# A change to a kernel

A Trainium2 kernel in raw Bass for eight cores. Each change is traced through the code before it is run; then its result is given, and at the end why.

## The inputs

From the reference program:

~~~python
D_MODEL = 1024
BATCH = 8
SEQ = 4096
DEPTH = 1
GRID_W = 64
CTX_LEN = 256
D_SSD = D_MODEL
SSD_HEADDIM = 64
SSD_HEADS = D_SSD // SSD_HEADDIM
SSD_GROUPS = 4
SSD_HEADS_PER_GROUP = SSD_HEADS // SSD_GROUPS
SSD_STATE = 128
CONV_W = 5
CHUNK = 128
CONV_DIM = D_SSD + 2 * SSD_GROUPS * SSD_STATE
D_FOURIER = D_MODEL // 2
FOURIER_GROUPS = 4
FOURIER_CH = D_FOURIER // FOURIER_GROUPS
D_MIX = D_SSD + D_FOURIER
D_PROJ = D_SSD + CONV_DIM + 2 * SSD_HEADS + D_FOURIER
N_EXPERT_GROUPS = 4
EXPERTS_PER_GROUP = 8
N_EXPERTS = N_EXPERT_GROUPS * EXPERTS_PER_GROUP
TOP_K_INNER = 2
D_EXPERT = D_MODEL // 2
EXPERT_BLOCK = 128
EPS = 1e-6
def setup_inputs(seed: int = 0) -> dict:
    key = jax.random.key(seed)
    ks = jax.random.split(key, 26)
    f32 = jnp.float32
    def nrm(k, shape, scale):
        return jax.random.normal(k, shape, f32) * scale
    def gain(k, shape):
        return 1.0 + 0.05 * jax.random.normal(k, shape, f32)
    dt0 = jnp.exp(jax.random.uniform(ks[10], (DEPTH, 2, SSD_HEADS), f32,
                                     math.log(1e-3), math.log(1e-1)))
    dt_bias = dt0 + jnp.log(-jnp.expm1(-dt0))
    a_log = jnp.log(jax.random.uniform(ks[11], (DEPTH, 2, SSD_HEADS), f32, 1.0, 16.0))
    return {
        'x': nrm(ks[0], (BATCH, SEQ, D_MODEL), 1.0),
        'c': nrm(ks[1], (BATCH, D_MODEL), 1.0),
        'ctx': nrm(ks[2], (BATCH, CTX_LEN, D_MODEL), 1.0),
        'c_ctx': nrm(ks[3], (D_MODEL,), 1.0),
        'w_mod': nrm(ks[4], (DEPTH, D_MODEL, 6 * D_MODEL), D_MODEL ** -0.5),
        'b_mod': nrm(ks[5], (DEPTH, 6 * D_MODEL), 0.02),
        'norm1': gain(ks[6], (DEPTH, D_MODEL)),
        'w_in': nrm(ks[7], (DEPTH, D_MODEL, D_PROJ), D_MODEL ** -0.5),
        'conv_w': nrm(ks[8], (DEPTH, CONV_W, CONV_DIM), CONV_W ** -0.5),
        'conv_b': nrm(ks[9], (DEPTH, CONV_DIM), 0.02),
        'dt_bias': dt_bias,
        'a_log': a_log,
        'd_skip': gain(ks[12], (DEPTH, SSD_HEADS)),
        'ssd_norm': gain(ks[13], (DEPTH, D_SSD)),
        'w_four': nrm(ks[14], (DEPTH, FOURIER_GROUPS, FOURIER_CH, FOURIER_CH), FOURIER_CH ** -0.5),
        'w_out': nrm(ks[15], (DEPTH, D_MIX, D_MODEL), D_MIX ** -0.5),
        'norm2': gain(ks[16], (DEPTH, D_MODEL)),
        'w_rg': nrm(ks[17], (DEPTH, D_MODEL, N_EXPERT_GROUPS), D_MODEL ** -0.5),
        'b_rg': nrm(ks[18], (DEPTH, N_EXPERT_GROUPS), 0.01),
        'w_re': nrm(ks[19], (DEPTH, N_EXPERT_GROUPS, D_MODEL, EXPERTS_PER_GROUP), D_MODEL ** -0.5),
        'b_re': nrm(ks[20], (DEPTH, N_EXPERT_GROUPS, EXPERTS_PER_GROUP), 0.01),
        'w_eg': nrm(ks[21], (DEPTH, N_EXPERTS, D_MODEL, D_EXPERT), D_MODEL ** -0.5),
        'w_eu': nrm(ks[22], (DEPTH, N_EXPERTS, D_MODEL, D_EXPERT), D_MODEL ** -0.5),
        'w_ed': nrm(ks[23], (DEPTH, N_EXPERTS, D_EXPERT, D_MODEL), D_EXPERT ** -0.5),
        'final_norm': gain(ks[24], (D_MODEL,)),
    }
~~~

## The kernel

This version passes the check below. Parts that the changes do not touch are left out, as marked.

~~~python
import contextlib
import numpy as np
import ml_dtypes
import concourse.bass as bass
import concourse.mybir as mybir
from concourse.bass_utils import run_bass_kernel_spmd
F32 = mybir.dt.float32
BF16 = mybir.dt.bfloat16
ALU = mybir.AluOpType
AF = mybir.ActivationFunctionType
AX = mybir.AxisListType
D = 1024
KC = 8
# ... lines 14 to 16 left out
NT = T // 128
# ... lines 18 to 20 left out
def _consts():
# ... lines 22 to 32 left out
    c["cs"] = np.concatenate([np.cos(ang), -np.sin(ang)], axis=1).astype(np.float32).astype(ml_dtypes.bfloat16)
    n = (128 * np.arange(32)[None, :] + k[:, None]).astype(np.int64)
    kk = (512 * np.arange(8)[:, None] + np.arange(512)[None, :]).astype(np.int64)
    m = (n[None, :, :, None] * kk[:, None, None, :]) % 4096
    a = (2.0 * np.pi / 4096.0) * m.astype(np.float64)
    tab = np.stack([np.cos(a), np.sin(a)], axis=3)
    c["dft_tab"] = np.ascontiguousarray(tab.astype(np.float32).astype(ml_dtypes.bfloat16))
    return c
_CONSTS = None
def _get_consts():
    global _CONSTS
# ... lines 44 to 51 stand in the diff
PP_N1, PP_BMOD, PP_N2, PP_SN = 0, 8, 56, 64
ORTHO = 1.0 / float(np.sqrt(4096.0 * 128.0))
def build():
    nc = bass.Bass("TRN2", target_bir_lowering=False)
    def din(name, shape, dt=F32):
        return nc.dram_tensor(name, list(shape), dt, kind="ExternalInput").ap()
    def dtmp(name, shape, dt):
        return nc.dram_tensor(name, list(shape), dt).ap()
    x_d = din("x", [T, D])
    ctx_d = din("ctx", [TC, D])
    cvec_d = din("cvec", [128, KC, 2])
# ... lines 63 to 66 left out
    w_in_d = din("w_in", [D, DPROJ])
    cpar_d = din("cpar", [128, 16, 6])
    rbig_d = din("rbig", [128, 6, D])
    rp_d = din("rp", [128, 128])
    masks_d = din("masks", [128, 5, 128])
    w_four_d = din("w_four", [4, 128, 128])
    w_out_d = din("w_out", [1536, D])
    wr_d = din("wr", [128, KC, 36])
    w_eg_d = din("w_eg", [32, 128, KC, 512])
    w_eu_d = din("w_eu", [32, 128, KC, 512])
# ... lines 77 to 83 stand in the diff
    four_s = dtmp("four_s", [4, 128, T], BF16)
    x1_s = dtmp("x1_s", [T, D], F32)
# ... lines 86 to 93 stand in the diff
    bt_s = dtmp("bt_s", [TA, 512], BF16)
    y_s = dtmp("y_s", [T, 1024], F32)
    yb_s = dtmp("yb_s", [T, 1024], F32)
    w_in_v = w_in_d.rearrange("(kc p) n -> p kc n", p=128)
    w_mod_v = w_mod_d.rearrange("(kc p) n -> p kc n", p=128)
    xs_v = xs_s.rearrange("(i p) c -> p i c", p=128)
# ... lines 100 to 107 stand in the diff
        return scope[0].enter_context(nc.sbuf_tensor("sb_" + name, list(shape), dt))
    def sem(name):
        return stk.enter_context(nc.semaphore(name))
    @contextlib.contextmanager
    def region():
        prev = scope[0]
        with contextlib.ExitStack() as inner:
            scope[0] = inner
            yield
        scope[0] = prev
    with stk, nc.Block() as block:
        banks = [stk.enter_context(nc.psum_tensor("ps_bank%d" % i, [128, 512], F32)) for i in range(8)]
        psm, pst, psA = banks[0], banks[1:3], banks[3:7]
        ident_f = sb("ident_f", [128, 128])
        ident_b = sb("ident_b", [128, 128], BF16)
# ... lines 123 to 137 left out
        with region():
# ... lines 139 to 168 left out
            with region():
# ... lines 170 to 173 left out
                cbm = [[sb("cbm%d_%d" % (c, i), [128, 128], BF16) for i in range(2)] for c in range(4)]
                Rb = [[sb("Rb%d_%d" % (c, i), [128, 512]) for i in range(2)] for c in range(4)]
                Eb = [sb("Eb%d" % c, [128, 512]) for c in range(4)]
                MTb = [[sb("MTb%d_%d" % (c, i), [128, 512], BF16) for i in range(2)] for c in range(4)]
                tmpb = [[sb("tmpb%d_%d" % (c, i), [128, 256]) for i in range(2)] for c in range(4)]
                yout = [[sb("yout%d_%d" % (c, i), [128, 256]) for i in range(2)] for c in range(4)]
                xdb = [[sb("xdb%d_%d" % (c, i), [128, 256], BF16) for i in range(2)] for c in range(4)]
                xddb = [[sb("xddb%d_%d" % (c, i), [128, 256], BF16) for i in range(2)] for c in range(4)]
                h32 = [sb("h32_%d" % c, [128, 256]) for c in range(4)]
                h16 = [sb("h16_%d" % c, [128, 256], BF16) for c in range(4)]
# ... lines 184 to 190 stand in the diff
            with region():
                wz = sb("wz", [128, KC, 1024], BF16)
# ... lines 193 to 226 left out
            Asum = sb("Asum", [128, NT * 32])
            rank = sb("rank", [128, NT, 32])
# ... lines 229 to 254 stand in the diff
            yb2 = [sb("yb2_%d" % i, [128, D]) for i in range(NF)]
            x1f = [sb("x1f%d" % i, [128, D]) for i in range(NF)]
# ... lines 257 to 272 left out
        def mod_sp(sp):
            sp.dma_start(out=ident_f[:, :], in_=ident_f_d[:, :]).then_inc(d_const, 16)
            sp.dma_start(out=ident_b[:, :], in_=ident_b_d[:, :]).then_inc(d_const, 16)
# ... lines 276 to 283 left out
        def mod_act(act):
            act.wait_ge(d_const, 64)
            act.activation(out=svec[:, :, :], in_=cvec[:, :, :], func=AF.Silu).then_inc(s_silu, 1)
# ... lines 287 to 290 left out
        def mod_pe(pe):
            pe.wait_ge(s_silu, 1)
            for blk in range(12):
                b = wm[blk % 2]
                pe.wait_ge(d_wm[blk % 2], 16 * (blk // 2 + 1))
                if blk >= 4:
# ... lines 297 to 300 left out
                    for kc in range(KC):
                        mm = pe.matmul(banks[1 + blk % 2][:, :], lhsT=svb[:, kc, :], rhs=b[:, kc, :], start=(kc == 0), stop=(kc == KC - 1))
                    mm.then_inc(s_modg, 1)
                for j in range(4):
                    cj = blk * 4 + j
                    for kc in range(KC):
                        mm = pe.matmul(psm[:, cj * 2:cj * 2 + 2], lhsT=b[:, kc, j * 128:(j + 1) * 128], rhs=svec[:, kc, :],
                                       start=(kc == 0), stop=(kc == KC - 1))
                mm.then_inc(s_modc, 1)
        def mod_dve(dve):
            dve.wait_ge(s_silu, 1)
            dve.wait_ge(s_svb, 1)
            dve.tensor_copy(out=svb[:, :, :], in_=svec[:, :, 0:1].to_broadcast([128, KC, 128])).then_inc(s_svb, 1)
            dve.wait_ge(d_rbig, 32)
            for blk in range(4, 12):
                gi, hb = GI[blk], blk % 2
                dve.wait_ge(s_modg, blk - 3)
                dve.tensor_tensor(out=g12[:, gi, hb * 512:(hb + 1) * 512], in0=banks[1 + hb][:, :],
                                  in1=rbig[:, gi, hb * 512:(hb + 1) * 512], op=ALU.add).then_inc(s_g12, 1)
            dve.wait_ge(s_modc, 12)
            dve.tensor_tensor(out=modT[:, :, :], in0=psm[:, 0:96].rearrange("p (c two) -> p c two", two=2),
                              in1=pp[:, PP_BMOD:PP_BMOD + 48].unsqueeze(2).to_broadcast([128, 48, 2]), op=ALU.add).then_inc(s_g12, 1)
            dve.wait_ge(s_g12, 9)
            dve.scalar_tensor_tensor(out=scA[:, :, :], in0=modT[:, 8:16, :], scalar=1.0,
                                     in1=pp[:, PP_N1:PP_N1 + 8].unsqueeze(2).to_broadcast([128, KC, 2]), op0=ALU.add, op1=ALU.mult)
            dve.scalar_tensor_tensor(out=g12[:, 3, :], in0=g12[:, 3, :], scalar=1.0, in1=rbig[:, 4, :], op0=ALU.add, op1=ALU.mult)
            dve.scalar_tensor_tensor(out=scB[:, :], in0=modT[:, 32:40, 0], scalar=1.0, in1=pp[:, PP_N2:PP_N2 + 8], op0=ALU.add, op1=ALU.mult)
        d_zero = sem("d_zero")
        d_x = [sem("d_x%d" % i) for i in range(3)]
        s_sq, s_rs, s_xn, s_ut_tr, s_utm, s_uT = sem("s_sq"), sem("s_rs"), sem("s_xn"), sem("s_ut_tr"), sem("s_utm"), sem("s_uT")
        def xsrc(i):
            return ctx_d[i * 128:(i + 1) * 128, :] if i < 2 else x_d[(i - 2) * 128:(i - 1) * 128, :]
        def norm1_sp(sp):
# ... lines 334 to 357 left out
        def norm1_pe(pe):
            for i in range(NTA):
                ptb = pst[i % 2][:, :].bitcast(BF16)
# ... lines 361 to 363 left out
                for kc in range(KC):
                    mm = pe.transpose(ptb[:, kc * 128:(kc + 1) * 128], xn[i % 2][:, kc * 128:(kc + 1) * 128], ident_b[:, :])
                mm.then_inc(s_ut_tr, 1)
        def norm1_dve(dve):
            dve.wait_ge(s_rs, 1)
            dve.reciprocal(out=rs[:, :], in_=rs[:, :]).then_inc(s_rs, 1)
            for i in range(NTA):
                which = 1 if i < 2 else 0
                dve.wait_ge(s_ut_tr, i + 1)
                if i >= 2:
                    dve.wait_ge(s_uT, i - 1)
# ... lines 375 to 381 stand in the diff
                pool.wait_ge(s_utm, i + 1)
                pool.tensor_tensor(out=uT[:, :, i * 128:(i + 1) * 128], in0=utmp[i % 2][:, :, :],
                                   in1=modT[:, 0:8, which:which + 1].to_broadcast([128, KC, 128]), op=ALU.add).then_inc(s_uT, 1)
# ... lines 385 to 389 left out
        d_cast = [sem("d_cast%d" % i) for i in range(4)]
        s_pre0, s_cmm, s_cev, s_tap, s_silu2 = sem("s_pre0"), sem("s_cmm"), sem("s_cev"), sem("s_tap"), sem("s_silu2")
# ... lines 392 to 398 stand in the diff
            for n in range(first, min(last, 96)):
                if n >= 4:
                    pool.wait_ge(d_cast[n % 4], 16 * (n // 4))
                pool.dma_start(out=cast_list[n][0], in_=cast_list[n][1]).then_inc(d_cast[n % 4], 16)
# ... lines 403 to 406 left out
        def conv_sp(sp):
# ... lines 408 to 410 left out
            for cc in range(16):
# ... lines 412 to 414 left out
                if cc < 12:
                    sp.wait_ge(s_ctk, 5 * cc + 5)
                    dst = xs_v[:, :, cc * 128:(cc + 1) * 128] if cc < 8 else bt_v[:, :, (cc - 8) * 128:(cc - 7) * 128]
                    sp.dma_start(out=dst, in_=tokb[:, :, :]).then_inc(d_tokb, 16)
# ... lines 419 to 435 left out
        def conv_pe(pe):
            for cc in range(16):
# ... lines 438 to 440 left out
                for tb in range(9):
# ... lines 442 to 445 left out
                    for kc in range(KC):
                        mm = pe.matmul(psA[g % 4][:, 0:n], lhsT=wb[:, kc, j * 128:(j + 1) * 128], rhs=uT[:, kc, tok0:tok0 + n],
                                       start=(kc == 0), stop=(kc == KC - 1))
                    mm.then_inc(s_cmm, 1)
                if cc < 12:
                    pe.wait_ge(s_silu2, 2 * cc + 2)
                    for gi in range(5):
# ... lines 453 to 455 left out
                        ptb = pst[q % 2][:, :].bitcast(BF16)
                        for i in range(8 * gi, min(8 * gi + 8, NTA)):
                            mm = pe.transpose(ptb[:, (i % 8) * 128:(i % 8 + 1) * 128], post[cc % 2][:, i * 128:(i + 1) * 128], ident_b[:, :])
# ... lines 459 to 461 left out
            for c3 in range(3):
                for i in range(16 * c3, min(16 * c3 + 16, NTA)):
                    for kc in range(KC):
                        mm = pe.matmul(psA[c3][:, (i % 16) * 32:(i % 16 + 1) * 32], lhsT=uT[:, kc, i * 128:(i + 1) * 128], rhs=wdt[:, kc, :],
# ... lines 466 to 476 left out
        def conv_act(act):
            act.wait_ge(s_pre0, 2)
            for cc in range(16):
# ... lines 480 to 482 left out
                for tb in range(9):
                    n, _, off = tb_span(tb)
# ... lines 485 to 555 left out
        def fproj_pe(pe):
            pe.wait_ge(d_wf, 16)
            for k in range(32):
# ... lines 559 to 562 left out
                for kc in range(KC):
                    mm = pe.matmul(psA[k % 4][:, :], lhsT=wf[:, kc, g * 128:(g + 1) * 128], rhs=uT[:, kc, tok0:tok0 + 512],
# ... lines 565 to 925 left out
        def out_pe(pe):
            pe.wait_ge(d_e2, 32)
            pe.wait_ge(d_e, 32)
            for n in range(NE):
# ... lines 930 to 947 left out
                for c in range(2):
# ... lines 949 to 951 left out
                    for kc in range(KC):
                        mm = pe.transpose(ptb[:, kc * 128:(kc + 1) * 128], yzb[c][:, kc * 128:(kc + 1) * 128], ident_b[:, :])
                    mm.then_inc(s_om[c], 1)
                for nb in range(2):
                    for c in range(2):
                        i = 2 * n + c
                        pe.wait_ge(s_ov[c], ov(n, V_CAT))
                        for k in range(12):
                            lh = catT[c][:, k, :] if k < 8 else four_sb[:, k - 8, i * 128:(i + 1) * 128]
                            mm = pe.matmul(banks[4 * c + 1 + nb][:, :], lhsT=lh, rhs=wout[:, k, nb * 512:(nb + 1) * 512], start=(k == 0), stop=(k == 11))
                        mm.then_inc(s_om[c], 1)
                for h2 in range(2):
                    for c in range(2):
                        pe.wait_ge(s_op[c], op_(n, P_H))
                        for k4 in range(4):
                            kc = 4 * h2 + k4
                            mm = pe.transpose(banks[4 * c + 1 + h2][:, k4 * 128:(k4 + 1) * 128], hn[c][:, kc * 128:(kc + 1) * 128], ident_f[:, :])
                        mm.then_inc(s_om[c], 1)
                for c in range(2):
                    pe.wait_ge(s_oa[c], oa(n, A_HT))
                    pe.wait_ge(s_ov[c], ov(n, V_HT))
                    for kc in range(KC):
                        mm = pe.matmul(banks[4 * c + 3][:, 0:36], lhsT=hT32[c][:, kc, :], rhs=wr[:, kc, :], start=(kc == 0), stop=(kc == KC - 1))
# ... lines 975 to 1058 left out
        s_rt = sem("s_rt")
# ... lines 1060 to 1069 left out
        def route_dve(dve):
# ... lines 1071 to 1083 left out
            dve.tensor_tensor(out=r_le[:, :, :, :], in0=lgall[:, :, 4:36].rearrange("p t (g x) -> p t g x", x=8),
                              in1=rp[:, 84:116].rearrange("p (g x) -> p g x", x=8).unsqueeze(1).to_broadcast([128, NT, 4, 8]), op=ALU.add).then_inc(s_rt, 1)
            dve.wait_ge(s_rt, 8)
            dve.tensor_tensor(out=r_le[:, :, :, :], in0=r_le[:, :, :, :], in1=r_oh[:, :, :].unsqueeze(3).to_broadcast([128, NT, 4, 8]), op=ALU.mult).then_inc(s_rt, 1)
            dve.wait_ge(s_rt, 9)
            dve.tensor_reduce(out=r_sel[:, :, :], in_=r_le[:, :, :, :].rearrange("p t g x -> p t x g"), axis=AX.X, op=ALU.add).then_inc(s_rt, 1)
            dve.wait_ge(s_rt, 10)
            dve.tensor_reduce(out=r_m1[:, :], in_=r_sel[:, :, :], axis=AX.X, op=ALU.max).then_inc(s_rt, 1)
            dve.wait_ge(s_rt, 11)
            dve.tensor_tensor(out=r_o1[:, :, :], in0=r_sel[:, :, :], in1=bc(r_m1[:, :], 8), op=ALU.is_equal).then_inc(s_rt, 1)
            dve.wait_ge(s_rt, 12)
            dve.scalar_tensor_tensor(out=r_s2[:, :, :], in0=r_o1[:, :, :], scalar=-1.0e30, in1=r_sel[:, :, :], op0=ALU.mult, op1=ALU.add).then_inc(s_rt, 1)
            dve.wait_ge(s_rt, 13)
            dve.tensor_reduce(out=r_m2[:, :], in_=r_s2[:, :, :], axis=AX.X, op=ALU.max).then_inc(s_rt, 1)
            dve.wait_ge(s_rt, 14)
            dve.tensor_tensor(out=r_o2[:, :, :], in0=r_s2[:, :, :], in1=bc(r_m2[:, :], 8), op=ALU.is_equal).then_inc(s_rt, 1)
            dve.tensor_tensor(out=r_e2[:, :], in0=r_m2[:, :], in1=r_m1[:, :], op=ALU.subtract).then_inc(s_rt, 1)
            dve.wait_ge(s_rt, 17)
            dve.tensor_scalar(out=gates[:, 0, :], in0=r_e2[:, :], scalar1=1.0, scalar2=None, op0=ALU.add).then_inc(s_rt, 1)
# ... lines 1103 to 1105 left out
            dve.tensor_tensor(out=gates[:, 0, :], in0=gates[:, 0, :], in1=r_sg[:, :], op=ALU.mult).then_inc(s_rt, 1)
            dve.wait_ge(s_rt, 20)
            dve.tensor_tensor(out=gates[:, 1, :], in0=gates[:, 0, :], in1=r_e2[:, :], op=ALU.mult).then_inc(s_rt, 1)
            for j, o in enumerate((r_o1, r_o2)):
                dve.tensor_tensor(out=gx(OH[j]), in0=o[:, :, :].unsqueeze(2).to_broadcast([128, NT, 4, 8]),
                                  in1=r_oh[:, :, :].unsqueeze(3).to_broadcast([128, NT, 4, 8]), op=ALU.mult).then_inc(s_rt, 1)
            dve.wait_ge(s_rt, 23)
            dve.tensor_tensor(out=Asum[:, :], in0=OH[0][:, :, :].rearrange("p t e -> p (t e)"), in1=OH[1][:, :, :].rearrange("p t e -> p (t e)"),
                              op=ALU.add).then_inc(s_rt, 1)
# ... lines 1115 to 1119 left out
            for ti in range(1, NT):
                dve.wait_ge(s_rt, 32 + ti)
                dve.tensor_tensor(out=PTb[:, ti, :], in0=PTb[:, ti - 1, :], in1=TTb[:, ti - 1, :], op=ALU.add).then_inc(s_rt, 1)
            dve.wait_ge(s_rt, 64)
# ... lines 1124 to 1131 stand in the diff
            for ex in range(1, 32):
                dve.wait_ge(s_rt, 68 + ex)
                dve.tensor_tensor(out=sblk[:, ex:ex + 1], in0=sblk[:, ex - 1:ex], in1=nblk[:, ex - 1:ex], op=ALU.add).then_inc(s_rt, 1)
            dve.wait_ge(s_rt, 100)
# ... lines 1136 to 1307 stand in the diff
        d_fnb, s_fv, s_fp, s_fa = sem("d_fnb"), sem("s_fv"), sem("s_fp"), sem("s_fa")
        def final_sp(sp):
# ... lines 1310 to 1322 left out
        def final_pool(pool):
            def gather(m):
                for j, t in enumerate((ya, yb2)):
                    pool.indirect_dma_start(out=t[m % NF][:, :], out_offset=None, in_=y_sorted[:, :],
                                            in_offset=bass.IndirectOffsetOnAxis(ap=sloti[:, j, m:m + 1], axis=0)).then_inc(d_ya[m % NF], 16)
            for m in range(NF - 1):
                gather(m)
            for i in range(NT):
# ... lines 1331 to 1337 left out
                pool.tensor_tensor(out=o1[:, :], in0=o1[:, :], in1=g12[:, 1, :], op=ALU.mult).then_inc(s_fp, 1)
                pool.wait_ge(s_fp, 2 * i + 1)
                pool.wait_ge(d_x1f[i % NF], 16 * (i // NF + 1))
                pool.tensor_tensor(out=o1[:, :], in0=o1[:, :], in1=x1f[i % NF][:, :], op=ALU.add).then_inc(s_fp, 1)
        def final_act(act):
            for i in range(NT):
                par = i % 2
                act.wait_ge(s_fp, 2 * i + 2)
                if i >= 2:
                    act.wait_ge(d_out[par], 16 * (i // 2))
# ... lines 1348 to 1352 left out
        def final_dve(dve):
            dve.wait_ge(d_fnb, 16)
            for i in range(NT):
                q, par = i % NF, i % 2
# ... lines 1357 to 1479 left out
def _prep_inputs(inputs, b):
# ... lines 1481 to 1517 left out
    wr = np.concatenate([g("w_rg")[0], g("w_re")[0].transpose(1, 0, 2).reshape(D, 32)], axis=1)
    m["wr"] = np.ascontiguousarray(wr.reshape(KC, 128, 36).transpose(1, 0, 2))
# ... lines 1520 to 1529 stand in the diff
    m["dft_tab"] = c["dft_tab"]
    m["rp"] = rp
    m["masks"] = np.ascontiguousarray(np.stack([c["m_le"], c["m_gt"], c["m_ge"], c["m_lt"], c["ones"]], axis=1))
    m["ident_f"] = c["ident_f"]
    m["ident_b"] = c["ident_b"]
    return m
def kernel(**inputs):
# ... lines 1537 to 1539 left out
    return np.stack([r["out"] for r in res.results], axis=0)
~~~

## The check

Each version is built for the chip and then run in the instruction-level simulator with its race detector on. The run must end, and the outputs must be finite and agree with the reference within bounds. A version can fail by a data race, a semaphore race, a deadlock, NaN or inf, wrong values, a read of memory that it has not written, or a refusal by the build. The simulator fills memory that was never written with NaN and refuses most reads of bytes that still belong to an earlier tile. The race detector takes semaphore waits and drains, with what follows from them, as order. Queue order serves between TensorE's matmuls and transposes, except in the row-tile case below; on another engine it does not order a compute instruction's write after an earlier compute instruction's read, whatever the distance. It also counts as data races, when nothing orders them, two engines on one PSUM bank and 32-partition quadrant, reads included; two matmuls from different row tiles of one tiling mode into one bank and quadrant; and two Pool instructions in which different Q7 cores both read or both write the same 16 partitions, the cores being counted from each operand's start partition. A wait on an engine's compute instruction covers its earlier compute instructions. Most reads of SBUF or PSUM bytes last written under another tensor's name are refused, padding included.

## Change 1, to the kernel above

~~~diff
--- before.py
+++ after.py
@@ -44,8 +44,11 @@
     if _CONSTS is None:
         _CONSTS = _consts()
     return _CONSTS
-BS = 512
-NB = 48
+BS = 128
+NB = 96
+NSTR = 4
+NPS = NB // NSTR
+SKIP = 8192.0
 NDT = NTA * 32
 I32 = mybir.dt.int32
 RP_DTB, RP_ALOG, RP_DSKIP = 0, 32, 64
@@ -77,7 +80,7 @@
     w_ed_d = din("w_ed", [32, 128, 4, D])
     cs_d = din("cs", [128, 256], BF16)
     dft_d = din("dft_tab", [8, 128, 32, 2, 512], BF16)
-    hc_d = din("hc", [128, 128])
+    hc_d = din("hc", [128, 136])
     zeros_d = din("zeros", [2048, D], BF16)
     out_d = nc.dram_tensor("out", [T, D], F32, kind="ExternalOutput").ap()
     f_s = dtmp("f_s", [4, 128, T], BF16)
@@ -86,8 +89,7 @@
     h_s = dtmp("h_s", [T, D], BF16)
     hs_sorted = dtmp("hs_sorted", [NB * BS, D], BF16)
     y_sorted = dtmp("y_sorted", [NB * BS, D], F32)
-    wgs = dtmp("wgs", [32 * 128, 4096], BF16)
-    wus = dtmp("wus", [32 * 128, 4096], BF16)
+    wgu = dtmp("wgu", [32 * 128, 8192], BF16)
     wds = dtmp("wds", [32 * 128, 4096], BF16)
     bc_s = dtmp("bc_s", [8, 128, TA], BF16)
     xs_s = dtmp("xs_s", [TA, 1024], BF16)
@@ -100,8 +102,6 @@
     bt_v = bt_s.rearrange("(i p) c -> p i c", p=128)
     four_v = four_s.rearrange("g p t -> p g t")
     y_v = [y_s.rearrange("(i p) c -> p i c", p=128), yb_s.rearrange("(i p) c -> p i c", p=128)]
-    hs_v = hs_sorted.rearrange("(b s p) d -> b p s d", s=4, p=128)
-    ys_v = y_sorted.rearrange("(b s p) d -> b p s d", s=4, p=128)
     stk = contextlib.ExitStack()
     scope = [stk]
     def sb(name, shape, dt=F32):
@@ -184,7 +184,7 @@
         gates = sb("gates", [128, 2, NT])
         sloti = sb("sloti", [128, 2, NT], I32)
         widx = sb("widx", [128, NB], I32)
-        hc = sb("hc", [128, 128])
+        hc = sb("hc", [128, 136])
         masksE = sb("masksE", [128, 2, 128])
         with region():
             lgall = sb("lgall", [128, NT, 36])
@@ -229,26 +229,26 @@
             TTb = sb("TTb", [128, NT, 32])
             PTb = sb("PTb", [128, NT, 32])
             cnt = sb("cnt", [128, 32])
-            cmpj = sb("cmpj", [128, 32, 16])
+            cmpj = sb("cmpj", [128, 32, 32])
             nblk = sb("nblk", [128, 32])
             sblk = sb("sblk", [128, 32])
             eblk = sb("eblk", [128, 32])
             cmpb = sb("cmpb", [128, NB, 32])
             ebf = sb("ebf", [128, NB])
+            same = sb("same", [128, NB])
             tmpr = sb("tmpr", [128, NT, 32])
             slotf = sb("slotf", [128, 2, NT])
-        NH = 4
+        NH, NY = 4, 4
         with region():
             hsb = [sb("hsb%d" % i, [128, D], BF16) for i in range(NH)]
-        with region():
-            Wg = [[sb("Wg%d_%d" % (c, i), [128, KC * 512], BF16) for i in range(2)] for c in range(2)]
-            Wu = [[sb("Wu%d_%d" % (c, i), [128, KC * 512], BF16) for i in range(2)] for c in range(2)]
-            Wd = [[sb("Wd%d_%d" % (c, i), [128, 4 * D], BF16) for i in range(2)] for c in range(2)]
-            hsblk = [[sb("hsblk%d_%d" % (c, i), [128, 4, D], BF16) for i in range(2)] for c in range(2)]
-            hTblk = [sb("hTblk%d" % c, [128, KC, BS], BF16) for c in range(2)]
-            actT = [sb("actT%d" % c, [128, 4, BS], BF16) for c in range(2)]
-            sgb = [[sb("sgb%d_%d" % (c, i), [128, 512]) for i in range(2)] for c in range(2)]
-            yblk = [[sb("yblk%d_%d" % (c, i), [128, D]) for i in range(2)] for c in range(2)]
+            Wgu = [sb("Wgu%d" % s, [128, 2 * KC * 512], BF16) for s in range(NSTR)]
+            Wd = [sb("Wd%d" % s, [128, 4 * D], BF16) for s in range(NSTR)]
+            hsblk = [sb("hsblk%d" % i, [128, D], BF16) for i in range(NH)]
+            hTb = [sb("hTx%d" % i, [128, KC, 128], BF16) for i in range(2)]
+            sgb = [sb("sgb%d" % i, [128, 512]) for i in range(2)]
+            actb = [sb("actb%d" % i, [128, 512], BF16) for i in range(2)]
+            actT = [sb("actT%d" % i, [128, 4, 128], BF16) for i in range(2)]
+            yblk = [sb("yblk%d" % i, [128, D]) for i in range(NY)]
         NF = 3
         with region():
             ya = [sb("ya%d" % i, [128, D]) for i in range(NF)]
@@ -375,7 +375,7 @@
                 dve.tensor_tensor(out=utmp[i % 2][:, :, :], in0=pst[i % 2][:, :].bitcast(BF16).rearrange("p (k t) -> p k t", k=KC),
                                   in1=scA[:, :, which:which + 1].to_broadcast([128, KC, 128]), op=ALU.mult).then_inc(s_utm, 1)
         def norm1_pool(pool):
-            for b in range(12):
+            for b in range(NB * BS // 2048):
                 pool.dma_start(out=hs_sorted[b * 2048:(b + 1) * 2048, :], in_=zeros_d[:, :]).then_inc(d_zero, 16)
             for i in range(NTA):
                 which = 1 if i < 2 else 0
@@ -392,7 +392,7 @@
         s_ctr, s_ctk, s_dtm, s_dtv, s_dta = sem("s_ctr"), sem("s_ctk"), sem("s_dtm"), sem("s_dtv"), sem("s_dta")
         CL = TA + 4
         cast_list = []
-        for src, dst in ((w_eg_d, wgs), (w_eu_d, wus), (w_ed_d, wds)):
+        for src, dst in ((w_eg_d, wgu[:, 0:4096]), (w_eu_d, wgu[:, 4096:8192]), (w_ed_d, wds)):
             for ex in range(32):
                 cast_list.append((dst[ex * 128:(ex + 1) * 128, :], src.rearrange("e p k f -> e p (k f)")[ex]))
         def cast_weights(pool, first, last):
@@ -1124,8 +1124,8 @@
             dve.tensor_tensor(out=cnt[:, :], in0=PTb[:, NT - 1, :], in1=TTb[:, NT - 1, :], op=ALU.add).then_inc(s_rt, 1)
             dve.tensor_tensor(out=rank[:, :, :], in0=rank[:, :, :], in1=PTb[:, :, :], op=ALU.add).then_inc(s_rt, 1)
             dve.wait_ge(s_rt, 65)
-            dve.tensor_tensor(out=cmpj[:, :, :], in0=cnt[:, :].unsqueeze(2).to_broadcast([128, 32, 16]),
-                              in1=hc[:, 0:16].unsqueeze(1).to_broadcast([128, 32, 16]), op=ALU.is_gt).then_inc(s_rt, 1)
+            dve.tensor_tensor(out=cmpj[:, :, :], in0=cnt[:, :].unsqueeze(2).to_broadcast([128, 32, 32]),
+                              in1=hc[:, 0:32].unsqueeze(1).to_broadcast([128, 32, 32]), op=ALU.is_gt).then_inc(s_rt, 1)
             dve.wait_ge(s_rt, 67)
             dve.tensor_reduce(out=nblk[:, :], in_=cmpj[:, :, :], axis=AX.X, op=ALU.add).then_inc(s_rt, 1)
             dve.memset(sblk[:, 0:1], 0.0).then_inc(s_rt, 1)
@@ -1136,172 +1136,196 @@
             dve.tensor_tensor(out=eblk[:, :], in0=sblk[:, :], in1=nblk[:, :], op=ALU.add).then_inc(s_rt, 1)
             dve.wait_ge(s_rt, 101)
             dve.tensor_tensor(out=cmpb[:, :, :], in0=eblk[:, :].unsqueeze(1).to_broadcast([128, NB, 32]),
-                              in1=hc[:, 16:16 + NB].unsqueeze(2).to_broadcast([128, NB, 32]), op=ALU.is_le).then_inc(s_rt, 1)
+                              in1=hc[:, 32:32 + NB].unsqueeze(2).to_broadcast([128, NB, 32]), op=ALU.is_le).then_inc(s_rt, 1)
             dve.wait_ge(s_rt, 102)
             dve.tensor_reduce(out=ebf[:, :], in_=cmpb[:, :, :], axis=AX.X, op=ALU.add).then_inc(s_rt, 1)
             dve.wait_ge(s_rt, 103)
             dve.tensor_scalar(out=ebf[:, :], in0=ebf[:, :], scalar1=31.0, scalar2=128.0, op0=ALU.min, op1=ALU.mult).then_inc(s_rt, 1)
             dve.wait_ge(s_rt, 104)
-            dve.tensor_tensor(out=ebf[:, :], in0=ebf[:, :], in1=hc[:, 80:81].to_broadcast([128, NB]), op=ALU.add).then_inc(s_rt, 1)
+            dve.tensor_tensor(out=same[:, 1:NB], in0=ebf[:, 1:NB], in1=ebf[:, 0:NB - 1], op=ALU.is_equal).then_inc(s_rt, 1)
             dve.wait_ge(s_rt, 105)
+            dve.memset(same[:, 0:NB:NPS], 0.0).then_inc(s_rt, 1)
+            dve.tensor_tensor(out=ebf[:, :], in0=ebf[:, :], in1=hc[:, 128:129].to_broadcast([128, NB]), op=ALU.add).then_inc(s_rt, 1)
+            dve.wait_ge(s_rt, 107)
+            dve.scalar_tensor_tensor(out=ebf[:, :], in0=same[:, :], scalar=SKIP, in1=ebf[:, :], op0=ALU.mult, op1=ALU.add).then_inc(s_rt, 1)
+            dve.wait_ge(s_rt, 108)
             dve.tensor_copy(out=widx[:, :], in_=ebf[:, :]).then_inc(s_rt, 1)
             dve.tensor_scalar(out=sblk[:, :], in0=sblk[:, :], scalar1=float(BS), scalar2=None, op0=ALU.mult).then_inc(s_rt, 1)
-            dve.wait_ge(s_rt, 107)
+            dve.wait_ge(s_rt, 110)
             dve.tensor_tensor(out=rank[:, :, :], in0=rank[:, :, :], in1=sblk[:, :].unsqueeze(1).to_broadcast([128, NT, 32]), op=ALU.add).then_inc(s_rt, 1)
             for j in range(2):
-                dve.wait_ge(s_rt, 108 + 2 * j)
+                dve.wait_ge(s_rt, 111 + 2 * j)
                 dve.tensor_tensor(out=tmpr[:, :, :], in0=rank[:, :, :], in1=OH[j][:, :, :], op=ALU.mult).then_inc(s_rt, 1)
-                dve.wait_ge(s_rt, 109 + 2 * j)
+                dve.wait_ge(s_rt, 112 + 2 * j)
                 dve.tensor_reduce(out=slotf[:, j, :], in_=tmpr[:, :, :], axis=AX.X, op=ALU.add).then_inc(s_rt, 1)
-            dve.wait_ge(s_rt, 112)
+            dve.wait_ge(s_rt, 115)
             dve.tensor_copy(out=sloti[:, 0, :], in_=slotf[:, 0, :])
             dve.tensor_copy(out=sloti[:, 1, :], in_=slotf[:, 1, :])
         d_hs = [sem("d_hs%d" % i) for i in range(NH)]
         d_sc = [sem("d_sc%d" % i) for i in range(NH)]
+        d_wgu = [sem("d_wgu%d" % s) for s in range(NSTR)]
+        d_wd = [sem("d_wd%d" % s) for s in range(NSTR)]
+        blk_of = lambda t: (t % NSTR) * NPS + t // NSTR
+        last_w = nc.gpsimd.alloc_register("last_w")
+        def gather_w(pool, t, wt, src, done):
+            b = blk_of(t)
+            pool.indirect_dma_start(out=wt[t % NSTR][:, :], out_offset=None, in_=src[:, :],
+                                    in_offset=bass.IndirectOffsetOnAxis(ap=widx[:, b:b + 1], axis=0),
+                                    bounds_check=last_w, oob_is_err=False).then_inc(done[t % NSTR], 16)
         def sort_sp(sp):
             for i in range(NT):
                 if i >= NH:
                     sp.wait_ge(d_sc[i % NH], 32 * (i // NH))
                 sp.dma_start(out=hsb[i % NH][:, :], in_=h_s[i * 128:(i + 1) * 128, :]).then_inc(d_hs[i % NH], 16)
         def sort_pool(pool):
-            pool.wait_ge(d_zero, 192)
+            pool.reg_mov(last_w, 32 * 128 - 1)
+            pool.wait_ge(d_zero, 16 * (NB * BS // 2048))
             for i in range(NT):
                 pool.wait_ge(d_hs[i % NH], 16 * (i // NH + 1))
                 for j in range(2):
                     pool.indirect_dma_start(out=hs_sorted[:, :], out_offset=bass.IndirectOffsetOnAxis(ap=sloti[:, j, i:i + 1], axis=0),
                                             in_=hsb[i % NH][:, :], in_offset=None).then_inc(d_sc[i % NH], 16)
+            for i in range(4):
+                pool.wait_ge(d_cast[i], 16 * 24)
+            for t in range(NSTR):
+                gather_w(pool, t, Wgu, wgu, d_wgu)
+                gather_w(pool, t, Wd, wds, d_wd)
             for i in range(NH):
                 pool.wait_ge(d_sc[i], 32 * (NT // NH))
-        d_w = [[sem("d_w%d_%d" % (c, i)) for i in range(2)] for c in range(2)]
-        d_hb = [[sem("d_hb%d_%d" % (c, i)) for i in range(2)] for c in range(2)]
-        d_yb = [[sem("d_yb%d_%d" % (c, i)) for i in range(2)] for c in range(2)]
-        s_xm = [sem("s_xm%d" % c) for c in range(2)]
-        s_xa = [sem("s_xa%d" % c) for c in range(2)]
-        s_xv = [sem("s_xv%d" % c) for c in range(2)]
-        NX = NB // 2
-        xm_t = lambda n, j: 20 * n + j + 1
-        xm_g = lambda n, fc: 20 * n + 4 + 2 * fc + 1
-        xm_u = lambda n, fc: 20 * n + 4 + 2 * fc + 2
-        xm_d = lambda n, k: 20 * n + 12 + k + 1
-        xe_t = lambda n, j: 10 * n + j // 2 + 1
-        xe_f = lambda n, fc: 10 * n + 2 + fc + 1
-        xe_y = lambda n, s: 10 * n + 6 + s + 1
+        d_hb = [sem("d_hb%d" % i) for i in range(NH)]
+        d_yb = [sem("d_yb%d" % i) for i in range(NY)]
+        s_xhm, s_xg, s_xu, s_xam, s_xd = sem("s_xhm"), sem("s_xg"), sem("s_xu"), sem("s_xam"), sem("s_xd")
+        s_xha, s_xhv, s_xsg, s_xact, s_xat, s_xya, s_xyv = (sem("s_xha"), sem("s_xhv"), sem("s_xsg"), sem("s_xact"), sem("s_xat"),
+                                                            sem("s_xya"), sem("s_xyv"))
+        ph, pa, pg, pu, pd = banks[0], banks[1], banks[2:4], banks[4:6], banks[6:8]
+        phb, pab = ph[:, :].bitcast(BF16), pa[:, :].bitcast(BF16)
         def expert_pool(pool):
-            for i in range(4):
-                pool.wait_ge(d_cast[i], 16 * 24)
-            for n in range(NX):
-                for c in range(2):
-                    b, par = 2 * n + c, n % 2
-                    if n >= 2:
-                        pool.wait_ge(s_xm[c], xm_d(n - 2, 7))
-                    for wt, src in ((Wg, wgs), (Wu, wus), (Wd, wds)):
-                        pool.indirect_dma_start(out=wt[c][par][:, :], out_offset=None, in_=src[:, :],
-                                                in_offset=bass.IndirectOffsetOnAxis(ap=widx[:, b:b + 1], axis=0)).then_inc(d_w[c][par], 16)
+            for t in range(NSTR, NB):
+                pool.wait_ge(s_xu, t - NSTR + 1)
+                gather_w(pool, t, Wgu, wgu, d_wgu)
+                if t >= NSTR + 1:
+                    pool.wait_ge(s_xd, t - NSTR)
+                    gather_w(pool, t - 1, Wd, wds, d_wd)
+            pool.wait_ge(s_xd, NB - NSTR)
+            gather_w(pool, NB - 1, Wd, wds, d_wd)
+            for s in range(NSTR):
+                pool.wait_ge(d_wgu[s], 16 * NPS)
+                pool.wait_ge(d_wd[s], 16 * NPS)
         def expert_sp(sp):
-            for c in range(2):
-                sp.dma_start(out=hsblk[c][0][:, :, :], in_=hs_v[c]).then_inc(d_hb[c][0], 16)
-            for n in range(NX):
-                for c in range(2):
-                    if n + 1 < NX:
-                        if n >= 1:
-                            sp.wait_ge(s_xm[c], xm_t(n - 1, 3))
-                        sp.dma_start(out=hsblk[c][(n + 1) % 2][:, :, :], in_=hs_v[2 * (n + 1) + c]).then_inc(d_hb[c][(n + 1) % 2], 16)
-                for s_ in range(4):
-                    for c in range(2):
-                        sp.wait_ge(s_xa[c], xe_y(n, s_))
-                        sp.wait_ge(s_xv[c], xe_y(n, s_))
-                        sp.dma_start(out=ys_v[2 * n + c][:, s_, :], in_=yblk[c][s_ % 2][:, :]).then_inc(d_yb[c][s_ % 2], 16)
-            for c in range(2):
-                for i in range(2):
-                    sp.wait_ge(d_yb[c][i], 32 * NX)
+            def load(t):
+                if t >= NH:
+                    sp.wait_ge(s_xhm, t - NH + 1)
+                b = blk_of(t)
+                sp.dma_start(out=hsblk[t % NH][:, :], in_=hs_sorted[b * BS:(b + 1) * BS, :]).then_inc(d_hb[t % NH], 16)
+            for t in range(NH):
+                load(t)
+            for t in range(NB):
+                if t + NH < NB:
+                    load(t + NH)
+                b = blk_of(t)
+                sp.wait_ge(s_xya, t + 1)
+                sp.wait_ge(s_xyv, t + 1)
+                sp.dma_start(out=y_sorted[b * BS:(b + 1) * BS, :], in_=yblk[t % NY][:, :]).then_inc(d_yb[t % NY], 16)
+            for i in range(NY):
+                sp.wait_ge(d_yb[i], 16 * (NB // NY))
         def expert_pe(pe):
-            for n in range(NX):
-                par = n % 2
-                for j2 in range(4):
-                    for c in range(2):
-                        if j2 == 0:
-                            pe.wait_ge(d_hb[c][par], 16 * (n // 2 + 1))
-                        if n:
-                            if j2 % 2 == 0:
-                                pe.wait_ge(s_xa[c], xe_y(n - 1, 2 + j2 // 2))
-                            else:
-                                pe.wait_ge(s_xv[c], xe_y(n - 1, 2 + j2 // 2))
-                        ptb = banks[4 * c + j2][:, :].bitcast(BF16)
-                        for kk in range(2):
-                            kc = 2 * j2 + kk
-                            for s_ in range(4):
-                                mm = pe.transpose(ptb[:, kk * 512 + s_ * 128:kk * 512 + (s_ + 1) * 128],
-                                                  hsblk[c][par][:, s_, kc * 128:(kc + 1) * 128], ident_b[:, :])
-                        mm.then_inc(s_xm[c], 1)
+            def turn_rows(t):
+                pe.wait_ge(d_hb[t % NH], 16 * (t // NH + 1))
+                if t >= 1:
+                    pe.wait_ge(s_xha, t)
+                    pe.wait_ge(s_xhv, t)
+                if t >= 2:
+                    pe.wait_ge(s_xat, t - 1)
+                for kc in range(KC):
+                    mm = pe.transpose((phb if kc < 4 else pab)[:, kc * 128:(kc + 1) * 128], hsblk[t % NH][:, kc * 128:(kc + 1) * 128], ident_b[:, :])
+                mm.then_inc(s_xhm, 1)
+            def gate_up(t):
+                pe.wait_ge(d_wgu[t % NSTR], 16 * (t // NSTR + 1))
+                pe.wait_ge(s_xha, t + 1)
+                pe.wait_ge(s_xhv, t + 1)
+                if t >= 2:
+                    pe.wait_ge(s_xact, t - 1)
+                for dst, off, done in ((pg[t % 2], 0, s_xg), (pu[t % 2], KC * 512, s_xu)):
+                    for kc in range(KC):
+                        mm = pe.matmul(dst[:, :], lhsT=hTb[t % 2][:, kc, :], rhs=Wgu[t % NSTR][:, off + kc * 512:off + (kc + 1) * 512],
+                                       start=(kc == 0), stop=(kc == KC - 1))
+                    mm.then_inc(done, 1)
+            def turn_act(t):
+                pe.wait_ge(s_xact, t + 1)
+                if t + 1 < NB:
+                    pe.wait_ge(s_xhv, t + 2)
                 for fc in range(4):
-                    for c in range(2):
-                        if fc == 0:
-                            pe.wait_ge(d_w[c][par], 48 * (n // 2 + 1))
-                            pe.wait_ge(s_xa[c], xe_t(n, 2))
-                            pe.wait_ge(s_xv[c], xe_t(n, 3))
-                        if fc >= 2:
-                            pe.wait_ge(s_xa[c], xe_f(n, fc - 2))
-                        for kc in range(KC):
-                            mm = pe.matmul(banks[4 * c + fc % 2][:, :], lhsT=Wg[c][par][:, kc * 512 + fc * 128:kc * 512 + (fc + 1) * 128],
-                                           rhs=hTblk[c][:, kc, :], start=(kc == 0), stop=(kc == KC - 1))
-                        mm.then_inc(s_xm[c], 1)
-                    for c in range(2):
-                        if fc >= 2:
-                            pe.wait_ge(s_xv[c], xe_f(n, fc - 2))
-                        for kc in range(KC):
-                            mm = pe.matmul(banks[4 * c + 2 + fc % 2][:, :], lhsT=Wu[c][par][:, kc * 512 + fc * 128:kc * 512 + (fc + 1) * 128],
-                                           rhs=hTblk[c][:, kc, :], start=(kc == 0), stop=(kc == KC - 1))
-                        mm.then_inc(s_xm[c], 1)
-                for s_ in range(4):
-                    for nb in range(2):
-                        for c in range(2):
-                            k = 2 * s_ + nb
-                            pe.wait_ge(s_xv[c], xe_f(n, 3))
-                            if k >= 4:
-                                pe.wait_ge(s_xa[c] if nb == 0 else s_xv[c], xe_y(n, s_ - 2))
-                            for fc in range(4):
-                                mm = pe.matmul(banks[4 * c + k % 4][:, :], lhsT=actT[c][:, fc, s_ * 128:(s_ + 1) * 128],
-                                               rhs=Wd[c][par][:, fc * D + nb * 512:fc * D + (nb + 1) * 512], start=(fc == 0), stop=(fc == 3))
-                            mm.then_inc(s_xm[c], 1)
+                    mm = pe.transpose(pab[:, fc * 128:(fc + 1) * 128], actb[t % 2][:, fc * 128:(fc + 1) * 128], ident_b[:, :])
+                mm.then_inc(s_xam, 1)
+            def down(t):
+                pe.wait_ge(d_wd[t % NSTR], 16 * (t // NSTR + 1))
+                pe.wait_ge(s_xat, t + 1)
+                if t >= 1:
+                    pe.wait_ge(s_xya, t)
+                    pe.wait_ge(s_xyv, t)
+                for nb in range(2):
+                    for fc in range(4):
+                        mm = pe.matmul(pd[nb][:, :], lhsT=actT[t % 2][:, fc, :], rhs=Wd[t % NSTR][:, fc * D + nb * 512:fc * D + (nb + 1) * 512],
+                                       start=(fc == 0), stop=(fc == 3))
+                mm.then_inc(s_xd, 1)
+            turn_rows(0)
+            for t in range(NB):
+                gate_up(t)
+                if t + 1 < NB:
+                    turn_rows(t + 1)
+                if t >= 1:
+                    down(t - 1)
+                turn_act(t)
+            down(NB - 1)
         def expert_act(act):
-            for n in range(NX):
-                for j2 in (0, 2):
-                    for c in range(2):
-                        act.wait_ge(s_xm[c], xm_t(n, j2))
-                        act.copy(out=hTblk[c][:, 2 * j2:2 * j2 + 2, :],
-                                 in_=banks[4 * c + j2][:, :].bitcast(BF16).rearrange("p (k t) -> p k t", k=2)).then_inc(s_xa[c], 1)
-                for fc in range(4):
-                    for c in range(2):
-                        act.wait_ge(s_xm[c], xm_g(n, fc))
-                        if fc >= 2:
-                            act.wait_ge(s_xv[c], xe_f(n, fc - 2))
-                        act.activation(out=sgb[c][fc % 2][:, :], in_=banks[4 * c + fc % 2][:, :], func=AF.Silu).then_inc(s_xa[c], 1)
-                for s_ in range(4):
-                    for c in range(2):
-                        act.wait_ge(s_xm[c], xm_d(n, 2 * s_))
-                        done = 2 * n + s_ // 2
-                        if done:
-                            act.wait_ge(d_yb[c][s_ % 2], 16 * done)
-                        act.copy(out=yblk[c][s_ % 2][:, 0:512], in_=banks[4 * c + (2 * s_) % 4][:, :]).then_inc(s_xa[c], 1)
+            def rows_a(t):
+                act.wait_ge(s_xhm, t + 1)
+                if t >= 2:
+                    act.wait_ge(s_xu, t - 1)
+                act.copy(out=hTb[t % 2][:, 0:4, :], in_=phb[:, 0:512].rearrange("p (k t) -> p k t", k=4)).then_inc(s_xha, 1)
+            def result_a(t):
+                act.wait_ge(s_xd, t + 1)
+                if t >= NY:
+                    act.wait_ge(d_yb[t % NY], 16 * (t // NY))
+                act.copy(out=yblk[t % NY][:, 0:512], in_=pd[0][:, :]).then_inc(s_xya, 1)
+            rows_a(0)
+            for t in range(NB):
+                act.wait_ge(s_xg, t + 1)
+                if t >= 2:
+                    act.wait_ge(s_xact, t - 1)
+                act.activation(out=sgb[t % 2][:, :], in_=pg[t % 2][:, :], func=AF.Silu).then_inc(s_xsg, 1)
+                if t + 1 < NB:
+                    rows_a(t + 1)
+                if t >= 1:
+                    result_a(t - 1)
+            result_a(NB - 1)
         def expert_dve(dve):
-            for n in range(NX):
-                for j2 in (1, 3):
-                    for c in range(2):
-                        dve.wait_ge(s_xm[c], xm_t(n, j2))
-                        dve.tensor_copy(out=hTblk[c][:, 2 * j2:2 * j2 + 2, :],
-                                        in_=banks[4 * c + j2][:, :].bitcast(BF16).rearrange("p (k t) -> p k t", k=2)).then_inc(s_xv[c], 1)
-                for fc in range(4):
-                    for c in range(2):
-                        dve.wait_ge(s_xm[c], xm_u(n, fc))
-                        dve.wait_ge(s_xa[c], xe_f(n, fc))
-                        dve.tensor_tensor(out=actT[c][:, fc, :], in0=banks[4 * c + 2 + fc % 2][:, :], in1=sgb[c][fc % 2][:, :], op=ALU.mult).then_inc(s_xv[c], 1)
-                for s_ in range(4):
-                    for c in range(2):
-                        dve.wait_ge(s_xm[c], xm_d(n, 2 * s_ + 1))
-                        done = 2 * n + s_ // 2
-                        if done:
-                            dve.wait_ge(d_yb[c][s_ % 2], 16 * done)
-                        dve.tensor_copy(out=yblk[c][s_ % 2][:, 512:1024], in_=banks[4 * c + (2 * s_ + 1) % 4][:, :]).then_inc(s_xv[c], 1)
+            def rows_v(t):
+                dve.wait_ge(s_xhm, t + 1)
+                if t >= 2:
+                    dve.wait_ge(s_xu, t - 1)
+                dve.tensor_copy(out=hTb[t % 2][:, 4:8, :], in_=pab[:, 512:1024].rearrange("p (k t) -> p k t", k=4)).then_inc(s_xhv, 1)
+            def result_v(t):
+                dve.wait_ge(s_xd, t + 1)
+                if t >= NY:
+                    dve.wait_ge(d_yb[t % NY], 16 * (t // NY))
+                dve.tensor_copy(out=yblk[t % NY][:, 512:1024], in_=pd[1][:, :]).then_inc(s_xyv, 1)
+            rows_v(0)
+            for t in range(NB):
+                dve.wait_ge(s_xu, t + 1)
+                dve.wait_ge(s_xsg, t + 1)
+                if t >= 2:
+                    dve.wait_ge(s_xam, t - 1)
+                dve.tensor_tensor(out=actb[t % 2][:, :], in0=pu[t % 2][:, :], in1=sgb[t % 2][:, :], op=ALU.mult).then_inc(s_xact, 1)
+                if t + 1 < NB:
+                    rows_v(t + 1)
+                if t >= 1:
+                    result_v(t - 1)
+                dve.wait_ge(s_xam, t + 1)
+                if t >= 2:
+                    dve.wait_ge(s_xd, t - 1)
+                dve.tensor_copy(out=actT[t % 2][:, :, :], in_=pab[:, 0:512].rearrange("p (k t) -> p k t", k=4)).then_inc(s_xat, 1)
+            result_v(NB - 1)
         d_ya = [sem("d_ya%d" % i) for i in range(NF)]
         d_x1f = [sem("d_x1f%d" % i) for i in range(NF)]
         d_out = [sem("d_out%d" % i) for i in range(2)]
@@ -1520,10 +1544,10 @@
     m["w_eg"] = np.ascontiguousarray(g("w_eg")[0].reshape(32, KC, 128, 512).transpose(0, 2, 1, 3))
     m["w_eu"] = np.ascontiguousarray(g("w_eu")[0].reshape(32, KC, 128, 512).transpose(0, 2, 1, 3))
     m["w_ed"] = np.ascontiguousarray(g("w_ed")[0].reshape(32, 4, 128, D).transpose(0, 2, 1, 3))
-    hc = np.zeros((128, 128), np.float32)
-    hc[:, 0:16] = (512.0 * np.arange(16))[None, :]
-    hc[:, 16:64] = np.arange(48, dtype=np.float32)[None, :]
-    hc[:, 80] = np.arange(128, dtype=np.float32)
+    hc = np.zeros((128, 136), np.float32)
+    hc[:, 0:32] = (128.0 * np.arange(32))[None, :]
+    hc[:, 32:128] = np.arange(96, dtype=np.float32)[None, :]
+    hc[:, 128] = np.arange(128, dtype=np.float32)
     m["hc"] = hc
     m["zeros"] = np.zeros((2048, D), dtype=ml_dtypes.bfloat16)
     m["cs"] = c["cs"]
~~~

### Trace

1. The diff in order.
   - Constants: BS 512→128, NB 48→96, new NSTR=4, NPS=24, SKIP=8192.
   - DRAM: hc widened to 136 columns, wgs and wus merged into wgu [4096, 8192], hs_v and ys_v removed.
   - SBUF: hc, cmpj, cmpb, same. The expert buffers now share a region with hsb, holding Wgu, Wd, hsblk, hTb, sgb, actb, actT, yblk.
   - norm1_pool zero loop; cast targets.
   - route_dve: column offsets, `same`, SKIP, s_rt from 105 up.
   - Sort: register last_w, gather_w, first gathers moved in.
   - Expert phase rewritten on all engines, with banks 0-7 as ph, pa, pg, pu, pd. Host hc refilled.

2. Capacity. 4096 tokens with two experts give 8192 rows. Blocks of 128 rows number at most 64 + 31 = 95, which fits 96. One expert may hold 4096 rows; `hc[:, 0:32]` holds 0..3968, so nblk reaches 32. hs_sorted has 12288 rows; the zero loop runs 12288/2048 = 6 times and the wait is 16·6 = 96. These agree.

3. Space. New region per partition: hsb 8 KiB, Wgu 64, Wd 32, hsblk 8, hTb 4, sgb 4, actb 2, actT 2, yblk 16, so 140 KiB. The old expert region was 32+32+32+32+16+8+8+16 = 176 KiB. It shrinks. The route region grows by 6144 (cmpb) + 2048 (cmpj) + 384 (same) bytes; its total cannot be formed. Semaphores go from 18 to 28 in these phases.

4. s_rt count. `same` follows wait 104 and makes 105. memset makes 106 and the hc add 107, both after wait 105, so the strided memset follows the write of columns 24, 48, 72, and the add to ebf follows the compare's reads. scalar_tensor_tensor waits 107 and makes 108. The copy and sblk scale make 109 and 110; rank waits 110 and makes 111. j=0: 112, 113; j=1 waits 113, makes 114, 115. The last wait is 115. Every RAW and WAR on VectorE has a wait. `same` column 0 is written by the memset, the others by the compare, so no NaN enters.

5. Skip logic. Could a skipped gather leave the wrong expert? blk_of(t) = (t%4)·24 + t//4: t=0,1,2,3 give 0,24,48,72; t=4 gives 1; t=95 gives 95. Slot t%4 sees consecutive b within one stream. same[b] compares b with b−1, and `same[:, 0:NB:NPS]` clears 0, 24, 48, 72, so each slot's first gather is real. A skipped index is at least 8192 > 4095 (last_w); a real one is at most 31·128+127 = 4095. All are exact in fp32. A skip therefore keeps the same expert's rows under the same tensor name. How the builder takes a register for bounds_check, and whether a skipped gather still counts 16, are not printed; the Trainium skill does say that on SWDGE all 16 engines post the increment whatever the transfer shape. reg_mov precedes every use.

6. Weight slots. Wgu gather t waits s_xu ≥ t−3, so gate_up(t−4) is done: t=4 needs 1, t=95 needs 92. Wd gather t−1, from t=5, waits s_xd ≥ t−4, so down(t−5), the slot's earlier user, is done. The tail gather 95 waits s_xd 92, covering down(91). One gather per slot is in flight, because gate_up waits d_wgu 16·(t//4+1) before s_xu can rise. That also meets the page's warning about two DMAs on one semaphore. Final waits are 16·24.

7. Moved gathers. Do they read wgu too early? The d_cast waits of 16·24 (96 casts over 4) now stand before them in sort_pool. widx comes from routing; the handover between phases is left out, but sloti crosses the same handover for the scatter. Wgu and hsb are in one region, so the overlap in time is harmless.

8. Bank 1 (pa) carries two uses, kc 4-7 in its upper half and actb transposes in its lower half. Does PE write while VectorE reads? turn_rows(t) waits s_xhv ≥ t and, for t ≥ 2, s_xat ≥ t−1, so actT copies through t−2 are over. At t=1 no act copy has started, since turn_act(0) is later on PE. turn_act(t) waits s_xhv ≥ t+2, so rows_v(t+1) is over; actT copy t−1 was covered by s_xat ≥ t in turn_rows(t+1). At t=95 there is no turn_rows, but down(94) waits s_xat ≥ 95. Closed. Bank 0 is read only by ACT, and turn_rows waits s_xha ≥ t.

9. Banks 2-5. gate_up(t) waits s_xact ≥ t−1, meaning product t−2 is done, which itself waited s_xsg for Silu t−2. Both readers are covered. Banks 6 and 7: down(t) waits s_xya ≥ t and s_xyv ≥ t. The single s_xd on the last matmul covers both halves, since matmuls complete in program order.

10. SBUF reuse. hTb: rows(t) waits s_xu ≥ t−1, so gate_up(t−2) is done. sgb: Silu t waits s_xact ≥ t−1. actb: product t waits s_xam ≥ t−1. actT: copy t waits s_xd ≥ t−1, so down(t−2) is done. yblk waits d_yb 16·(t//4), the exact count of earlier stores. hsblk load t waits s_xhm ≥ t−3. Nothing is open.

11. Deadlock by hand. t=0: gate_up(0), turn_rows(1) (s_xha 1, s_xhv 1 from rows(0)), turn_act(0) needs s_xact 1 and s_xhv 2. VectorE produces the product, then rows_v(1), then waits s_xam 1. It advances. Middle t=40: VectorE's result_v(39) needs s_xd 40 from down(39), which PE issues before turn_act(40); down(39) needs s_xat 40 from VectorE's trip 39. No cycle. Last: trip 95 skips rows, then down(95) needs s_xat 96, s_xya 95 and s_xyv 95; all come first. SP's load(t+4) before store t needs only s_xhm ≥ t+1.

12. Arithmetic and legality. lhsT is hTb[:, kc, 128 tokens], rhs 512 columns at kc·512 or 4096+kc·512, matching the casts into wgu halves. actb [token, f] transposed by fc gives actT [f, token]; Wd at fc·1024+nb·512 matches w_ed [128, 4, D]. Each matmul output is one bank. bf16 transposes have unit steps and even lengths. The product takes one PSUM input. The host's hc fills 0:32, 32:128 and 128 as read; its load line is left out.

13. Python names. The new name hTb, with the tensor named hTx, asks whether an earlier phase closes over hTb; the printed parts show no such use, and the rest is left out.

14. No printed line yields a fault. The riskiest new access is PE's write into bank 1 beside VectorE's read; `pe.wait_ge(s_xat, t - 1)` with `pe.wait_ge(s_xhv, t + 2)` closes it. Residual risk lies in the register-bounded gather and unseen names. The forecast is a pass.

Verdict before the run: it passes the check (chance of passing: 78 in 100).

### Result

The version passed the check. It also gave the right result on a Trainium2 chip.

## Why change 1 passed

A near version produced NaN or inf:

~~~text
NonfiniteError: hs_sorted has 67584 nan elements, 51.5625%
~~~

From that version to this one (the hunks that bear on the fault; 3 others are left out):

~~~diff
--- before.py
+++ after.py
@@ -82,4 +82,5 @@
     dft_d = din("dft_tab", [8, 128, 32, 2, 512], BF16)
     hc_d = din("hc", [128, 136])
+    zeros_d = din("zeros", [2048, D], BF16)
     out_d = nc.dram_tensor("out", [T, D], F32, kind="ExternalOutput").ap()
     f_s = dtmp("f_s", [4, 128, T], BF16)
@@ -325,4 +326,5 @@
             dve.scalar_tensor_tensor(out=g12[:, 3, :], in0=g12[:, 3, :], scalar=1.0, in1=rbig[:, 4, :], op0=ALU.add, op1=ALU.mult)
             dve.scalar_tensor_tensor(out=scB[:, :], in0=modT[:, 32:40, 0], scalar=1.0, in1=pp[:, PP_N2:PP_N2 + 8], op0=ALU.add, op1=ALU.mult)
+        d_zero = sem("d_zero")
         d_x = [sem("d_x%d" % i) for i in range(3)]
         s_sq, s_rs, s_xn, s_ut_tr, s_utm, s_uT = sem("s_sq"), sem("s_rs"), sem("s_xn"), sem("s_ut_tr"), sem("s_utm"), sem("s_uT")
@@ -374,4 +376,6 @@
                                   in1=scA[:, :, which:which + 1].to_broadcast([128, KC, 128]), op=ALU.mult).then_inc(s_utm, 1)
         def norm1_pool(pool):
+            for b in range(NB * BS // 2048):
+                pool.dma_start(out=hs_sorted[b * 2048:(b + 1) * 2048, :], in_=zeros_d[:, :]).then_inc(d_zero, 16)
             for i in range(NTA):
                 which = 1 if i < 2 else 0
@@ -1176,4 +1180,5 @@
         def sort_pool(pool):
             pool.reg_mov(last_w, 32 * 128 - 1)
+            pool.wait_ge(d_zero, 16 * (NB * BS // 2048))
             for i in range(NT):
                 pool.wait_ge(d_hs[i % NH], 16 * (i // NH + 1))
@@ -1543,4 +1550,5 @@
     hc[:, 128] = np.arange(128, dtype=np.float32)
     m["hc"] = hc
+    m["zeros"] = np.zeros((2048, D), dtype=ml_dtypes.bfloat16)
     m["cs"] = c["cs"]
     m["dft_tab"] = c["dft_tab"]
~~~

The easiest place to break was the padding in `hs_sorted`. Each expert's rows are rounded up to whole blocks of 128, and the scatter through `sloti` writes only the rows that hold tokens. `expert_sp`, however, loads all 96 blocks in full with `hs_sorted[b * BS:(b + 1) * BS, :]`. The line that keeps this right is `for b in range(NB * BS // 2048):`, whose six DMAs of 2048 rows fill all 12288. `pool.wait_ge(d_zero, 16 * (NB * BS // 2048))` then waits for 96, so no zero can land on a scattered row.

The near version has neither that loop nor its wait, nor the `zeros` input. Its message fits one block read: 67584 / 0.515625 = 131072 = 128·1024 elements. The NaN part is 67584 / 1024 = 66 rows, so 62 rows had been scattered and 66 were padding. The message names only `hs_sorted`; the one printed read of 128 of its rows is the `hsblk` load in `expert_sp`.

The deciding rule is the check's: memory never written holds NaN, and a run must stay finite. What stale padding would do on a chip was not run.

Bank 1, shared by row and activation transposes, is kept apart by the waits on `s_xat` and `s_xhv`.

The trace in hindsight. The forecast was right. Step 2 decided it, by counting 12288 rows, 6 zeroing DMAs and a wait of 96. It did not say that padding rows are read and would otherwise be NaN, and step 14 named bank 1 as the riskiest access instead.

Step 3 is false in one figure: its growth of the route region leaves out `ebf`, whose NB columns go from 48 to 96 and add 192 bytes per partition. The build took the larger region, so the forecast did not turn on it. 

Step 5's doubt about the register bound and the count of skipped gathers is settled by the pass and the chip result, as far as these inputs exercise it. Step 7's phase handover, step 3's route-region total and step 13's `hTb` name rested on left-out lines; the build and the run raised no objection to them.

To carry over. When a change resizes the blocks of a scattered buffer that is later read in whole blocks, check that the zero fill covers every block's padding and that its full semaphore count is waited for before the scatter.
